# Shortened kernel ends: a split final RMS norm for the last token block, later loads of the mixing constants, and an early activation warm-up

A Trainium2 kernel in raw Bass, reviewed for correctness before it was run.

## The reference

~~~python
import math
import jax, jax.numpy as jnp
from jax import lax
import numpy as np
D_MODEL = 1024
BATCH = 1
SEQ = 2048
DEPTH = 1
PLE_DIM = 256
RWKV_HEADS = 8
RWKV_HEAD_DIM = 64
RWKV_WIDTH = RWKV_HEADS * RWKV_HEAD_DIM
DECAY_LORA = 64
AAA_LORA = 64
MV_LORA = 32
GATE_LORA = 128
LNX_EPS = 64e-5
SWA_Q_HEADS = 8
SWA_KV_HEADS = 2
SWA_HEAD_DIM = 64
SWA_GROUP = SWA_Q_HEADS // SWA_KV_HEADS
SWA_WIDTH = SWA_Q_HEADS * SWA_HEAD_DIM
SWA_KV_WIDTH = SWA_KV_HEADS * SWA_HEAD_DIM
WINDOW = 128
BLOCK = 128
ATTN_SCALE = 1.0 / math.sqrt(SWA_HEAD_DIM)
REL_BUCKETS = 32
REL_MAX_DIST = 128
MIX_WIDTH = RWKV_WIDTH + SWA_WIDTH
D_FF = 4 * D_MODEL
NORM_EPS = 1e-6
RWKV_COLS = 3 * RWKV_WIDTH + DECAY_LORA + AAA_LORA + GATE_LORA
SWA_COLS = SWA_WIDTH + 2 * SWA_KV_WIDTH
IN_COLS = RWKV_COLS + SWA_COLS
kernel_name = "hymba_rwkv7_swa_sink_hybrid"
def rms_norm(x, g):
    xf = x.astype(jnp.float32)
    y = xf * lax.rsqrt(jnp.mean(xf * xf, axis=-1, keepdims=True) + NORM_EPS)
    return (y * g.astype(jnp.float32)).astype(x.dtype)
def token_shift(z, mu):
    prev = jnp.concatenate([jnp.zeros_like(z[:, :1]), z[:, :-1]], axis=1)
    return z + (prev - z) * mu
def t5_causal_bucket(dist):
    max_exact = REL_BUCKETS // 2
    n = jnp.maximum(dist, 0)
    nf = jnp.maximum(n, 1).astype(jnp.float32)
    large = max_exact + (jnp.log(nf / max_exact) / math.log(REL_MAX_DIST / max_exact)
                         * (REL_BUCKETS - max_exact)).astype(jnp.int32)
    large = jnp.minimum(large, REL_BUCKETS - 1)
    return jnp.where(n < max_exact, n, large)
def rwkv7_scan(r, decay, k, v, kk, a):
    def step(state, inp):
        r_t, w_t, k_t, v_t, kk_t, a_t = inp
        sa = jnp.einsum('bhvk,bhk->bhv', state, -kk_t)
        state = (state * w_t[:, :, None, :]
                 + sa[..., None] * (kk_t * a_t)[:, :, None, :]
                 + v_t[..., None] * k_t[:, :, None, :])
        y = jnp.einsum('bhvk,bhk->bhv', state, r_t)
        return state, y
    B, S, H, N = r.shape
    xs = tuple(jnp.swapaxes(t, 0, 1) for t in (r, decay, k, v, kk, a))
    s0 = jnp.zeros((B, H, N, N), jnp.float32)
    _, y = lax.scan(step, s0, xs)
    return jnp.swapaxes(y, 0, 1)
def swa_sink_attention(q, k, v, sinks, rel_bias):
    B, S = q.shape[0], q.shape[1]
    nb = S // BLOCK
    f32 = jnp.float32
    qb = q.astype(f32).reshape(B, nb, BLOCK, SWA_KV_HEADS, SWA_GROUP, SWA_HEAD_DIM)
    kb = k.astype(f32).reshape(B, nb, BLOCK, SWA_KV_HEADS, SWA_HEAD_DIM)
    vb = v.astype(f32).reshape(B, nb, BLOCK, SWA_KV_HEADS, SWA_HEAD_DIM)
    def with_prev(t):
        prev = jnp.concatenate([jnp.zeros_like(t[:, :1]), t[:, :-1]], axis=1)
        return jnp.concatenate([prev, t], axis=2)
    kw, vw = with_prev(kb), with_prev(vb)
    qi = jnp.arange(BLOCK)[:, None] + BLOCK
    ki = jnp.arange(2 * BLOCK)[None, :]
    dist = qi - ki
    blk = jnp.arange(nb)[:, None, None]
    valid = (dist >= 0) & (dist < WINDOW) & (blk * BLOCK + ki[None] - BLOCK >= 0)
    bias = rel_bias.astype(f32)[t5_causal_bucket(dist)]
    bias = jnp.transpose(bias, (2, 0, 1)).reshape(SWA_KV_HEADS, SWA_GROUP, BLOCK, 2 * BLOCK)
    logits = jnp.einsum('bnqhgd,bnkhd->bnhgqk', qb, kw) * ATTN_SCALE + bias
    logits = jnp.where(valid[None, :, None, None], logits, -jnp.inf)
    sink = sinks.astype(f32).reshape(SWA_KV_HEADS, SWA_GROUP)[None, None, :, :, None, None]
    m = jnp.maximum(jnp.max(logits, axis=-1, keepdims=True), sink)
    e = jnp.exp(logits - m)
    probs = e / (jnp.sum(e, axis=-1, keepdims=True) + jnp.exp(sink - m))
    out = jnp.einsum('bnhgqk,bnkhd->bnqhgd', probs, vw)
    return out.reshape(B, S, SWA_WIDTH).astype(q.dtype)
def setup_inputs(seed: int = 0) -> dict:
    key = jax.random.key(seed)
    ks = iter(jax.random.split(key, 40))
    f32 = jnp.float32
    def nrm(shape, scale):
        return jax.random.normal(next(ks), shape, f32) * scale
    def gain(shape):
        return 1.0 + nrm(shape, 0.05)
    L, Lm1 = DEPTH, DEPTH - 1
    return {
        "x": nrm((BATCH, SEQ, D_MODEL), 1.0),
        "p": nrm((DEPTH, BATCH, SEQ, PLE_DIM), 1.0),
        "norm_mix_g": gain((L, D_MODEL)),
        "w_in": nrm((L, D_MODEL, IN_COLS), D_MODEL ** -0.5),
        "mu_shift": jax.random.uniform(next(ks), (L, RWKV_COLS), f32),
        "w0": jax.random.uniform(next(ks), (L, RWKV_WIDTH), f32, -5.0, 0.0),
        "w_up": nrm((L, DECAY_LORA, RWKV_WIDTH), 0.1),
        "a0": nrm((L, RWKV_WIDTH), 0.1),
        "a_up": nrm((L, AAA_LORA, RWKV_WIDTH), 0.5 * AAA_LORA ** -0.5),
        "g_up": nrm((L, GATE_LORA, RWKV_WIDTH), GATE_LORA ** -0.5),
        "vres_down": nrm((Lm1, D_MODEL, MV_LORA), D_MODEL ** -0.5),
        "mu_vres": jax.random.uniform(next(ks), (Lm1, MV_LORA), f32),
        "v0": 1.0 + nrm((Lm1, RWKV_WIDTH), 0.1),
        "vres_up": nrm((Lm1, MV_LORA, RWKV_WIDTH), 0.5 * MV_LORA ** -0.5),
        "k_k": 0.85 + nrm((L, RWKV_WIDTH), 0.05),
        "k_a": 1.0 + nrm((L, RWKV_WIDTH), 0.05),
        "r_k": nrm((L, RWKV_HEADS, RWKV_HEAD_DIM), 0.1),
        "lnx_g": gain((L, RWKV_WIDTH)),
        "lnx_b": nrm((L, RWKV_WIDTH), 0.01),
        "sinks": nrm((L, SWA_Q_HEADS), 1.0),
        "rel_bias": nrm((REL_BUCKETS, SWA_Q_HEADS), 0.5),
        "w_out": nrm((L, MIX_WIDTH, D_MODEL), MIX_WIDTH ** -0.5),
        "norm_mlp_g": gain((L, D_MODEL)),
        "w_ff_up": nrm((L, D_MODEL, D_FF), D_MODEL ** -0.5),
        "w_ff_down": nrm((L, D_FF, D_MODEL), D_FF ** -0.5),
        "ple_proj": nrm((L, PLE_DIM, D_MODEL), PLE_DIM ** -0.5),
        "ple_norm_g": gain((L, D_MODEL)),
        "ple_gate": nrm((L, D_MODEL, D_MODEL), D_MODEL ** -0.5),
        "final_norm_g": gain((D_MODEL,)),
    }
def reference(x, p, norm_mix_g, w_in, mu_shift, w0, w_up, a0, a_up, g_up,
              vres_down, mu_vres, v0, vres_up, k_k, k_a, r_k, lnx_g, lnx_b,
              sinks, rel_bias, w_out, norm_mlp_g, w_ff_up, w_ff_down,
              ple_proj, ple_norm_g, ple_gate, final_norm_g):
    f32 = jnp.float32
    B, S = x.shape[0], x.shape[1]
    H, N = RWKV_HEADS, RWKV_HEAD_DIM
    v_first = None
    for i in range(DEPTH):
        h = rms_norm(x, norm_mix_g[i])
        w_cols = w_in[i]
        if i > 0:
            w_cols = jnp.concatenate([w_cols, vres_down[i - 1]], axis=1)
        z = h @ w_cols
        zs = token_shift(z[..., :RWKV_COLS].astype(f32), mu_shift[i].astype(f32))
        o = np.cumsum([RWKV_WIDTH, RWKV_WIDTH, RWKV_WIDTH, DECAY_LORA, AAA_LORA])
        r, k, v = zs[..., :o[0]], zs[..., o[0]:o[1]], zs[..., o[1]:o[2]]
        xw, xa, xg = zs[..., o[2]:o[3]], zs[..., o[3]:o[4]], zs[..., o[4]:]
        w = -jax.nn.softplus(-(w0[i].astype(f32) + jnp.tanh(xw) @ w_up[i].astype(f32))) - 0.5
        decay = jnp.exp(-jnp.exp(w))
        if i == 0:
            v_first = v
        else:
            zv = token_shift(z[..., IN_COLS:].astype(f32), mu_vres[i - 1].astype(f32))
            v = v + (v_first - v) * jax.nn.sigmoid(v0[i - 1].astype(f32) + zv @ vres_up[i - 1].astype(f32))
        a = jax.nn.sigmoid(a0[i].astype(f32) + xa @ a_up[i].astype(f32))
        g = jax.nn.sigmoid(xg) @ g_up[i].astype(f32)
        kk = (k * k_k[i].astype(f32)).reshape(B, S, H, N)
        kk = kk / jnp.maximum(jnp.linalg.norm(kk, axis=-1, keepdims=True), 1e-12)
        k = k * (1.0 + (a - 1.0) * k_a[i].astype(f32))
        rh, kh, vh = r.reshape(B, S, H, N), k.reshape(B, S, H, N), v.reshape(B, S, H, N)
        y = rwkv7_scan(rh, decay.reshape(B, S, H, N), kh, vh, kk, a.reshape(B, S, H, N))
        ym = jnp.mean(y, axis=-1, keepdims=True)
        yv = jnp.mean(jnp.square(y - ym), axis=-1, keepdims=True)
        y = ((y - ym) * lax.rsqrt(yv + LNX_EPS)).reshape(B, S, RWKV_WIDTH)
        y = (y * lnx_g[i].astype(f32) + lnx_b[i].astype(f32)).reshape(B, S, H, N)
        y = y + jnp.sum(rh * kh * r_k[i].astype(f32), axis=-1, keepdims=True) * vh
        rwkv_out = (y.reshape(B, S, RWKV_WIDTH) * g).astype(x.dtype)
        zq = z[..., RWKV_COLS:RWKV_COLS + SWA_WIDTH].reshape(B, S, SWA_Q_HEADS, SWA_HEAD_DIM)
        zk = z[..., RWKV_COLS + SWA_WIDTH:RWKV_COLS + SWA_WIDTH + SWA_KV_WIDTH].reshape(B, S, SWA_KV_HEADS, SWA_HEAD_DIM)
        zvv = z[..., RWKV_COLS + SWA_WIDTH + SWA_KV_WIDTH:IN_COLS].reshape(B, S, SWA_KV_HEADS, SWA_HEAD_DIM)
        swa_out = swa_sink_attention(zq, zk, zvv, sinks[i], rel_bias)
        x = x + jnp.concatenate([rwkv_out, swa_out], axis=-1) @ w_out[i]
        u = rms_norm(x, norm_mlp_g[i])
        x = x + jnp.square(jax.nn.relu(u @ w_ff_up[i])) @ w_ff_down[i]
        e = rms_norm(p[i] @ ple_proj[i], ple_norm_g[i])
        x = x + e * jax.nn.sigmoid(x @ ple_gate[i])
    return rms_norm(x, final_norm_g)
_drawn_inputs = setup_inputs
def setup_inputs(seed=0):
    import zlib
    import numpy as np
    out = dict(_drawn_inputs(seed))
    spreads = {}
    factors = {'w_up': 3.183,
     'a0': 3.799,
     'k_k': 14.715,
     'k_a': 2.73,
     'lnx_g': 3.455,
     'lnx_b': 30.276,
     'sinks': 8.0,
     'ple_norm_g': 3.36,
     'rel_bias': 3.228}
    for name, (base, spread) in spreads.items():
        noise = np.random.default_rng([zlib.crc32(name.encode()), seed]).standard_normal(out[name].shape)
        drawn = base * np.exp(spread * noise) if base else spread * noise
        out[name] = __import__('jax').numpy.asarray(drawn.astype(out[name].dtype))
    for name, factor in factors.items():
        out[name] = (out[name] * factor).astype(out[name].dtype)
    return out
~~~

## The kernel before

This version passed the check below.

Parts that the change does not touch are left out, as marked.

~~~python
from contextlib import ExitStack
import numpy as np
import concourse.bass as bass
from concourse import mybir
F32 = mybir.dt.float32
F32R = mybir.dt.float32r
ALU = mybir.AluOpType
ACT = mybir.ActivationFunctionType
AX = mybir.AxisListType
P = 128
SEQ, D, PLE, FF = 2048, 1024, 256, 4096
DK = D // P
TILES = SEQ // P
HEADS, HD = 8, 64
RW = HEADS * HD
PAIRS = RW // P
RWT = 14
ZT = 20
CH = 64
BUCKETS = 32
PADC = P
DECAY = float(np.exp(-0.5))
NEG = -1e30
NORM_EPS, LNX_EPS = 1e-6, 64e-5
EXT = 3 * P
HG, HGD = 4, FF // 4
TBK = 512
BLOCKS = SEQ // TBK
TPB = TBK // P
SUB = 32
LEVELS = 5
PV = {}
# ... lines 33 to 37 left out
NPV = _at
CC = {}
# ... lines 40 to 44 left out
NCC = _at
def shape_constants():
# ... lines 47 to 60 left out
    put("chunk_start", np.tile(np.arange(P) % CH != 0, (P, 1)))
# ... lines 62 to 80 left out
class Marks:
    def __init__(self, sem, steps):
        self.sem, self.steps, self.seen = sem, steps, 0
        self.place = {s: i for i, s in enumerate(steps)}
# ... lines 85 to 93 left out
NORM_PE = upto("turn", 4)
NORM_DVE = [f"{s}{j}" for j in range(TPB) for s in ("inv", "xn")] + upto("lo", DK)
NORM_ACT = [f"{s}{j}" for j in range(TPB) for s in ("ss", "rms")] + upto("hi", DK)
PROJ_PE = upto("z", ZT)
PROJ_ACT = upto("copy", ZT)
PROJ_DVE = [f"{s}{f}" for f in range(RWT) for s in ("first", "diff", "zs", "keep")]
MIX_PE = (["keys", "att0", "lora", "norm", "turn0", "pv0", "att1", "spread", "gate", "bonus", "turn1", "pv1", "beta", "alpha", "v",
           "kappa"] + upto("score", 4) + ["av"] + upto("mz", LEVELS)
          + ["q", "b", "uw", "sa0", "grow0", "sa1", "grow1", "y_in", "y", "out"])
MIX_ACT = ["tanh", "sig_g", "kk_sq", "vk", "sw", "av", "exp0", "esink0", "nrm", "pt0", "p_inc", "p_inv", "p_exc", "gate",
           "exp1", "esink1", "pt1", "att", "beta_t", "v_t", "level_mask", "avt", "y_rms"]
MIX_DVE = (["logit0", "max0", "top0", "neg0", "gap0", "den0", "inv0", "probs0", "cum", "ascale", "kk_max", "kk_inv", "kk",
# ... lines 106 to 110 left out
MIX_POOL = ["kk_raw", "cumx", "kmod", "kka", "xt64", "y_sq", "rw_yb", "rw_gate"]
MIX_STEPS = 29
# ... lines 113 to 117 left out
FIN_PE = (each("out", 2, 4) + upto("turn", 4)
          + per_group(lambda g, s: [f"up{g}_{i}" for i in range(8)] if s == "up" else [f"down{g}_{n}_{j}" for n in range(2) for j in range(4)],
                      ["pt"])
          + each("ple", 2, 4) + upto("xt", 4) + each("gate", 2, 4))
FIN_PE.insert(FIN_PE.index("up0_0") + 1, "inv_row")
FIN_ACT = (upto("ss0_", 4) + upto("ss1_", 3) + upto("hi", 4) + ["ss1_3"] + [f"hi{k}" for k in range(4, DK)] + ["rms", "inv_row"]
           + per_group(lambda g, s: [f"{s}{g}_{i}" for i in range(8) for s in ("square", "exact")] if s == "up" else [], upto("p_hi", 2))
           + each("e_copy", 2, 4) + upto("x2_hi", DK) + [f"{s}{j}" for s in ("ess", "erms") for j in range(4)]
           + each("sig", 2, 4))
FIN_DVE = (each("out_add", 2, 4) + upto("lo", 4) + ["ss"] + [f"lo{k}" for k in range(4, DK)] + ["inv"]
           + per_group(lambda g, s: [f"{s}{g}_{i}" for i in range(8) for s in ("relu", "h_lo")] if s == "up"
                       else [f"down_add{g}_{n}_{j}" for n in range(2) for j in range(4)], upto("p_lo", 2))
           + upto("x2_lo", DK) + [f"{s}{j}" for j in range(4) for s in ("einv", "e_norm")]
           + [f"{s}{n}_{j}" for n in range(2) for j in range(4) for s in ("gmul", "x_add")])
LAST_ACT = upto("fss", 4) + upto("frms", 4)
LAST_DVE = [f"{s}{j}" for j in range(4) for s in ("finv", "fout")]
FIN_CHUNKS = 8 + HG * 16 + 2 + 8
BESIDE_PROJ = (3, 4, 4, 5, 7, 8, 10, 13, 14, 14, 14, 15, 17, 19, 21, 22, 24, 25, 26, 27, 27, 27, 27, 28, 28, 29, 29, 31, 31, 32, 34,
               37, 38, 39, 40, 41, 42, 43, 43, 44, 45, 45, 46, 48, 50, 51, 52, 53, 54, 56, 57, 58, 59, 59, 59, 59, 61, 63, 63, 64, 65,
               66, 68, 70, 73, 74, 75, 75, 75, 76, 77, 78, 78, 78, 79, 80, 80, 81, 81, 81, 82, 83, 83, 84, 85, 85, 86, 86, 87, 89, 90,
               92, 93, 95, 97, 98, 98, 99, 100, 103, 104, 105, 106, 107, 108, 109, 110, 111, 112, 114, 115, 115, 117, 119, 119, 119)
BESIDE_FIN = (0, 1, 3, 4, 5, 5, 7, 7, 8, 9, 10, 13, 13, 14, 15, 19, 21, 23, 24, 26, 27, 29, 30, 31, 31, 33, 33, 35, 36, 36, 37, 39,
              40, 41, 43, 44, 46, 47, 47, 48, 50, 50, 51, 52, 53, 55, 56, 57, 58, 60, 62, 65, 66, 66, 67, 67, 69, 69, 70, 71, 74, 74,
              76, 77, 79, 80, 81, 81, 82, 83, 84, 87, 88, 90, 93, 94, 97, 98, 99, 101, 103, 104, 105, 107, 109, 109, 109, 110, 111,
              114, 114, 116, 119, 122, 124, 126, 127, 133, 135, 135, 137, 138, 140, 141, 142, 143, 144, 145, 146, 148, 149, 150, 152,
              152, 156, 156)
def side_by_side(fill, tiles, places):
# ... lines 145 to 167 left out
STAGES = {}
def norm_and_project(nc, x, w_in, params, consts, zT, onehot, rel_bias, skew):
    STAGES["project"] = (w_in, onehot, rel_bias)
def mix_tokens(nc, zT, mixT, params, consts, hrows, sinks, w_up, a_up, g_up, lnx_g, lnx_b, skew, w_out, first_block):
    STAGES["mix"] = (zT, hrows, sinks, w_up, a_up, g_up, lnx_g, lnx_b, skew)
def finish_layer(nc, x, p, mixT, out, params, consts, ple_g, final_g, w_out, w_up, w_down, w_ple, w_gate, first_block):
# ... lines 174 to 176 left out
    with ExitStack() as ctx:
        sb = lambda n, s, d=F32: ctx.enter_context(nc.sbuf_tensor(n, s, d))
        sem = lambda n: ctx.enter_context(nc.semaphore(n))
        ps = ctx.enter_context(nc.psum_tensor("ps", [P, 8, 512], F32))
# ... lines 181 to 241 left out
            sem("ident_in"), sem("relb_one"), sem("ext_ps"), sem("ext_sb"), sem("row_st"), sem("skew_st"), sem("bias_in"), sem("set_up"))
        raw_in = [*raw_in_pair, sem("raw_in2"), sem("raw_in3")]
        w_hi_done, w_lo_done, w_used = sem("w_hi_done"), sem("w_lo_done"), sem("w_used")
        x_tile_in = [sem(f"x_tile_in{j}") for j in range(TPB)]
        z_stored = [sem("z_stored0"), sem("z_stored1")]
        rw_in, qkv_in, rw_stored, att_stored = sem("rw_in"), sem("qkv_in"), sem("rw_stored"), sem("att_stored")
        x_in, p_in, h_in, out_stored = sem("x_in"), sem("p_in"), first_in, sem("out_stored")
        norm_pe, norm_act, norm_dve = Marks(sem("norm_pe"), NORM_PE), Marks(sem("norm_act"), NORM_ACT), Marks(sem("norm_dve"), NORM_DVE)
        proj_pe, proj_act, proj_dve = Marks(sem("proj_pe"), PROJ_PE), Marks(sem("proj_act"), PROJ_ACT), Marks(sem("proj_dve"), PROJ_DVE)
        mix_pe, mix_act, mix_dve, mix_pool = (Marks(sem("mix_pe"), MIX_PE), Marks(sem("mix_act"), MIX_ACT),
                                              Marks(sem("mix_dve"), MIX_DVE), Marks(sem("mix_pool"), MIX_POOL))
        fin_pe, fin_act, fin_dve = Marks(sem("fin_pe"), FIN_PE), Marks(sem("fin_act"), FIN_ACT), Marks(sem("fin_dve"), FIN_DVE)
        last_act, last_dve = Marks(sem("last_act"), LAST_ACT), Marks(sem("last_dve"), LAST_DVE)
        h_act, h_dve = Marks(sem("h_act"), upto("hi", 4)), Marks(sem("h_dve"), upto("lo", 4))
        CONSTS = 7
        proj_chunk = lambda b, f: b * ZT + f
        fin_chunk = lambda b, i: BLOCKS * ZT + b * FIN_CHUNKS + i
        LAST_CHUNK = fin_chunk(BLOCKS - 1, FIN_CHUNKS - 1)
        def weights(n):
            if n < BLOCKS * ZT:
                f = n % ZT
                return [w_in[f // 2][:, :, (f % 2) * P:(f % 2 + 1) * P]]
            i = (n - BLOCKS * ZT) % FIN_CHUNKS
            pairs = lambda w, at: [w[at // 2][:, (at % 2) * 2:(at % 2) * 2 + 2, :]]
            if i < 8:
# ... lines 267 to 279 left out
        with nc.Block() as block:
            @block.sync
            def _(sp):
                def load_weights(n):
# ... lines 284 to 289 left out
                    for c, src in enumerate(parts):
                        dst = raw[:, n % 4, c * width:(c + 1) * width].rearrange("p (k f) -> p k f", k=src.shape[1])
                        sp.dma_start(dst, src).then_inc(raw_in[n % 4], 16)
                def load_x_tiles(b):
                    for j in range(TPB) if b else (0, 2):
                        if b:
                            sp.wait_ge(*norm_dve.done(b - 1, f"xn{j}"))
                        sp.dma_start(xr[:, j, :], x[b * TBK + j * P:b * TBK + (j + 1) * P, :]).then_inc(x_tile_in[j], 16)
                def stored_z(t):
                    for s in range(2):
                        sp.wait_ge(z_stored[s], 16 * (ZT // 2) * (t // TPB + 1))
                def load_qkv(t):
                    stored_z(t)
# ... lines 303 to 356 left out
                def fin(b):
# ... lines 358 to 362 left out
                    for i in range(8):
                        chunk()
                        yield
                        if i == 0:
                            if b:
                                sp.wait_ge(*fin_dve.done(b - 1, "x_add1_3"))
                            else:
                                sp.wait_ge(*norm_dve.done(BLOCKS - 1, "xn3"))
                            sp.dma_start(xr[:, :, :], x[b * TBK:(b + 1) * TBK, :].rearrange("(j p) d -> p j d", p=P)).then_inc(x_in, 16)
                        if i == 5:
                            if b:
# ... lines 374 to 401 left out
                        chunk()
                        yield
                        if i == 0 and b < BLOCKS - 1:
                            load_h(b + 1)
                        if i == 3:
                            sp.wait_ge(*fin_dve.done(b, "e_norm3"))
                            load_gain(final_g)
                        yield
                def load_gain(of):
                    sp.dma_start(gain, of.broadcast_to([P, D])).then_inc(gain_in, 16)
                def store_out(b):
                    for j in range(TPB):
                        sp.wait_ge(*last_dve.done(b, f"fout{j}"))
                        sp.dma_start(out[b * TBK + j * P:b * TBK + (j + 1) * P, :], e[:, j, :]).then_inc(out_stored, 16)
                whole_program(norm, proj, mix, fin)
                store_out(BLOCKS - 1)
                sp.wait_ge(out_stored, 16 * TPB * BLOCKS)
            @block.gpsimd
            def _(pool):
                G = nc.gpsimd
                def low(n):
                    if n > LAST_CHUNK:
                        return
                    pool.wait_ge(w_hi_done, n + 1)
                    G.tensor_tensor(w_lo[:, n % 2, :], raw[:, n % 4, :], w_hi[:, n % 2, :].bitcast(F32), ALU.subtract).then_inc(w_lo_done, 1)
# ... lines 427 to 436 left out
                def mix(t):
                    r, k = zs[:, 0:4, :], zs[:, 4:8, :]
                    for step in range(MIX_STEPS):
# ... lines 440 to 452 left out
                        if step == 16:
                            pool.wait_ge(*mix_dve.done(t, "inv"))
                            G.tensor_tensor(xt64.rearrange("p q (h t) -> p q h t", h=2), xx[:, 1, :, :].unsqueeze(2).broadcast_to([P, HEADS, 2, SUB]),
                                            cst("half_sel").rearrange("p (h t) -> p h t", h=2).unsqueeze(1).broadcast_to([P, HEADS, 2, SUB]),
# ... lines 457 to 461 left out
                        if step == 27:
                            pool.wait_ge(*mix_dve.done(t, "rw"))
                            G.tensor_tensor(rw[:, :, :], rw[:, :, :], yb[:, :, :], ALU.add).then_inc(mix_pool.mark("rw_yb"), 1)
                            pool.wait_ge(*mix_pool.done(t, "rw_yb"))
                            pool.wait_ge(*mix_act.done(t, "gate"))
# ... lines 467 to 503 left out
            def _(pe):
                T = nc.tensor
# ... lines 506 to 891 left out
            def _(act):
                S = nc.scalar
                def high(n):
                    if n > LAST_CHUNK:
                        return
                    act.wait_ge(raw_in[n % 4], landed[n])
                    if n >= 2:
                        act.wait_ge(w_used, n)
                    S.activation(w_hi[:, n % 2, :], raw[:, n % 4, :], ACT.Copy).then_inc(w_hi_done, 1)
                def norm_sums(b, j):
                    act.wait_ge(x_tile_in[j], 16 * (b + 1))
                    if b and j == 0:
                        act.wait_ge(*norm_pe.done(b - 1, "turn3"))
                    S.activation(e[:, j, :], xr[:, j, :], ACT.Square, accum_out=stat[:, 0, j:j + 1]).then_inc(norm_act.mark(f"ss{j}"), 1)
                    act.wait_ge(*norm_act.done(b, f"ss{j}"))
                    S.activation(stat[:, 0, j:j + 1], stat[:, 0, j:j + 1], ACT.Sqrt, scale=1.0 / D, bias=eps[:, 0:1]).then_inc(
                        norm_act.mark(f"rms{j}"), 1)
                def norm_high(b, r):
                    act.wait_ge(*norm_pe.done(b, f"turn{r}"))
                    for k in (2 * r, 2 * r + 1):
                        S.activation(hT[b % 2][0][:, k, :], ps[:, norm_bank(b, k), :], ACT.Copy, scale=gain_of[0][:, k:k + 1]).then_inc(
                            norm_act.mark(f"hi{k}"), 1)
                def split_mix(b, c):
                    if c == 0:
                        act.wait_ge(h_in, 16 * (b + 1))
                    S.activation(h_hi[:, 2 * c:2 * c + 2, :], h_lo[:, 2 * c:2 * c + 2, :].bitcast(F32), ACT.Copy).then_inc(h_act.mark(f"hi{c}"), 1)
                def norm(b):
                    act.wait_ge(set_up, 2)
                    for j in range(TPB):
                        norm_sums(b, j)
                    high(0)
                    act.wait_ge(par_in, 16)
                    for r in range(4):
                        norm_high(b, r)
                    yield
                def bias_rows(f):
                    if f == 1:
                        act.wait_ge(ext_ps, 1)
                        S.activation(ext, ps[0:HEADS, M0, 0:EXT], ACT.Copy).then_inc(ext_sb, 1)
                        act.wait_ge(ext_sb, 1)
                        act.dma_start(bass.AP(skew, 0, [[P * EXT, HEADS], [1, EXT]]), ext).then_inc(row_st, 16)
                    if f == 3:
                        act.wait_ge(row_st, 16)
                        act.dma_start(bass.AP(skew, EXT, [[P * EXT, HEADS], [EXT, P - 1], [1, EXT]]),
                                      bass.AP(skew, 0, [[P * EXT, HEADS], [0, P - 1], [1, EXT]])).then_inc(skew_st, 16)
                    if f == 12:
                        act.wait_ge(skew_st, 16)
                        act.dma_start(bias[:, :, :], bass.AP(skew, P - 1, [[EXT - 1, P], [P * EXT, HEADS], [1, 2 * P]])).then_inc(bias_in, 16)
                def proj(b):
                    for f in range(ZT):
# ... lines 942 to 949 left out
                            elif b:
                                act.wait_ge(*proj_dve.done(b - 1, f"keep{RWT - 2 + f}"))
                            dst = zraw[:, f % 2, 1:TBK + 1]
                        else:
                            act.wait_ge(z_stored[f % 2], 16 * (b * (ZT // 2) + f // 2))
                            dst = tmp[:, f % 2, :]
                        S.activation(dst, ps[:, f % 2, :], ACT.Copy).then_inc(proj_act.mark(f"copy{f}"), 1)
                        if b == BLOCKS - 1 and f >= 18:
                            split_mix(0, 2 * (f - 18))
                            split_mix(0, 2 * (f - 18) + 1)
                        if b == 0:
                            bias_rows(f)
                        yield
                        if b < BLOCKS - 1 and f in (10, 12, 14, 16):
                            norm_high(b + 1, f // 2 - 5)
                            yield
                def mix(t):
                    after = lambda marks, step: act.wait_ge(*marks.done(t, step))
                    if t == 0:
                        act.wait_ge(mix_in_c, 16 * CONSTS)
                        act.wait_ge(set_up, 6)
                    def exps(r):
                        after(mix_dve, f"gap{r}")
                        for i in range(4):
                            o = S.activation(logit[:, i, :], logit[:, i, :], ACT.Exp, bias=neg[:, i:i + 1], accum_out=den[:, i:i + 1])
                        o.then_inc(mix_act.mark(f"exp{r}"), 1)
                        S.activation(esink[:, :], gap[:, :], ACT.Exp).then_inc(mix_act.mark(f"esink{r}"), 1)
                    def copy(step, dst, src, made):
                        after(mix_pe, made)
                        S.activation(dst, src, ACT.Copy).then_inc(mix_act.mark(step), 1)
                    for step in range(MIX_STEPS):
                        if step == 0:
# ... lines 982 to 984 left out
                            after(mix_pool, "kk_raw")
                            S.activation(work[:, T1, :], work[:, KK, :], ACT.Square).then_inc(mix_act.mark("kk_sq"), 1)
                            if t:
                                act.wait_ge(*mix_dve.done(t - 1, "state1"))
# ... lines 989 to 996 left out
                        if step == 2:
                            after(mix_pe, "norm")
                            S.activation(knorm[:, :], ps[:, M3, 0:HEADS], ACT.Sqrt).then_inc(mix_act.mark("nrm"), 1)
                        if step in (3, 7):
                            copy(f"pt{step // 7}", pt.rearrange("p kv b j t -> p kv (b j t)"), ps[:, M1:M3, :], f"turn{step // 7}")
                        if step == 3:
                            after(mix_dve, "cum")
                            S.activation(pp[:, 1, :, :], four(CUM), ACT.Exp, scale=-DECAY).then_inc(mix_act.mark("p_inc"), 1)
                            S.activation(four(PINV), four(CUM), ACT.Exp, scale=DECAY).then_inc(mix_act.mark("p_inv"), 1)
                            after(mix_pool, "cumx")
                            S.activation(pp[:, 0, :, :], four(SW), ACT.Exp, scale=-DECAY).then_inc(mix_act.mark("p_exc"), 1)
                        if step == 5:
                            if t:
# ... lines 1010 to 1026 left out
                def fin(b):
# ... lines 1028 to 1054 left out
                    for r in range(4):
# ... lines 1056 to 1058 left out
                        for k in (2 * r, 2 * r + 1):
                            S.activation(act_hi[:, k, :], ps[:, k % 4, :], ACT.Copy, scale=gain_of[1][:, k:k + 1]).then_inc(fin_act.mark(f"hi{k}"), 1)
                        yield
                    done(fin_dve, "ss")
                    S.activation(stat[:, 5, :], stat[:, 4, :], ACT.Sqrt, scale=1.0 / D, bias=eps[:, 0:1]).then_inc(fin_act.mark("rms"), 1)
                    for g in range(HG):
                        for i in range(8):
                            chunk()
                            yield
                            if g == 0 and i == 0:
                                done(fin_pe, "inv_row")
                                if b:
                                    act.wait_ge(out_stored, 16 * TPB * b)
                                S.activation(inv_row, ps[:, 3, :], ACT.Copy).then_inc(fin_act.mark("inv_row"), 1)
                            done(fin_dve, f"relu{g}_{i}")
                            S.activation(h_hi[:, i, :], tmp[:, i % 2, :], ACT.Square).then_inc(fin_act.mark(f"square{g}_{i}"), 1)
                            S.activation(tmp[:, i % 2, :], tmp[:, i % 2, :], ACT.Square).then_inc(fin_act.mark(f"exact{g}_{i}"), 1)
                            yield
                        if g == HG - 1:
                            done(fin_pe, "pt")
                            for k in range(2):
                                S.activation(act_hi[:, 6 + k, :], ps[:, k, :], ACT.Copy).then_inc(fin_act.mark(f"p_hi{k}"), 1)
                            yield
                        for i in range(8):
# ... lines 1083 to 1085 left out
                    for n in range(2):
                        chunk()
                        yield
                        for j in range(4):
                            done(fin_pe, f"ple{n}_{j}")
                            S.activation(e[:, j, n * 512:(n + 1) * 512], ps[:, j, :], ACT.Copy).then_inc(fin_act.mark(f"e_copy{n}_{j}"), 1)
                        yield
                    for r in range(4):
                        done(fin_pe, f"xt{r}")
                        for k in (2 * r, 2 * r + 1):
                            S.activation(act_hi[:, k, :], ps[:, k % 4, :], ACT.Copy).then_inc(fin_act.mark(f"x2_hi{k}"), 1)
                        yield
                    for i in range(8):
                        chunk()
                        yield
                        if i == 0:
                            for j in range(4):
                                done(fin_act, f"ess{j - 1}" if j else "e_copy1_3")
                                S.activation(junk, e[:, j, :], ACT.Square, accum_out=stat[:, 2, j:j + 1]).then_inc(fin_act.mark(f"ess{j}"), 1)
                            for j in range(4):
                                done(fin_act, f"ess{j}")
                                S.activation(stat[:, 2, j:j + 1], stat[:, 2, j:j + 1], ACT.Sqrt, scale=1.0 / D, bias=eps[:, 0:1]).then_inc(
                                    fin_act.mark(f"erms{j}"), 1)
                        if b < BLOCKS - 1 and i in (4, 5):
                            split_mix(b + 1, 2 * (i - 4))
                            split_mix(b + 1, 2 * (i - 4) + 1)
                        if i % 4 == 3:
                            n = i // 4
                            for j in range(4):
                                done(fin_pe, f"gate{n}_{j}")
                                if n or j >= 2:
                                    done(fin_dve, f"gmul{n if j >= 2 else n - 1}_{(j + 2) % 4}")
                                S.activation(tmp[:, j % 2, :], ps[:, j, :], ACT.Sigmoid).then_inc(fin_act.mark(f"sig{n}_{j}"), 1)
                        yield
                junk = tmp[:, :, :].rearrange("p a t -> p (a t)")
                def last_sum(b, j, to):
                    act.wait_ge(*fin_dve.done(b, f"x_add1_{j}"))
                    S.activation(to, e[:, j, :], ACT.Square, accum_out=stat[:, 3, j:j + 1]).then_inc(last_act.mark(f"fss{j}"), 1)
                def last_rms(b, j):
                    act.wait_ge(*last_act.done(b, f"fss{j}"))
                    S.activation(stat[:, 3, j:j + 1], stat[:, 3, j:j + 1], ACT.Sqrt, scale=1.0 / D, bias=eps[:, 0:1]).then_inc(
                        last_act.mark(f"frms{j}"), 1)
                def last_sums(b, part):
                    act.wait_ge(*fin_dve.done(b, "x_add1_3"))
                    for j in (2 * part, 2 * part + 1):
                        if j:
                            act.wait_ge(*last_act.done(b, f"fss{j - 1}"))
                        last_sum(b, j, junk)
                    if part:
                        for j in range(TPB):
                            last_rms(b, j)
                act.dma_start(con[:, 0:P], consts[:, 0:P]).then_inc(ident_in, 16)
                for j in (1, 3):
                    act.dma_start(xr[:, j, :], x[j * P:(j + 1) * P, :]).then_inc(x_tile_in[j], 16)
                act.dma_start(par[:, :], params).then_inc(par_in, 16)
                act.dma_start(oneh, onehot).then_inc(ext_in, 16)
                act.dma_start(relb[0:BUCKETS, :], rel_bias).then_inc(ext_in, 16)
                for dst, src in ((ones[:, :], hrows), (sink[:, :], sinks.broadcast_to([P, HEADS])),
                                 (lora[0:HD, :], w_lora), (lora[HD:P, :], a_lora), (gup[:, :], g_lora),
                                 (ln[:, 0, :], lnx_g.rearrange("o (f p) -> p (o f)", p=P)), (ln[:, 1, :], lnx_b.rearrange("o (f p) -> p (o f)", p=P))):
                    act.dma_start(dst, src, allow_slow_non_contiguous=True).then_inc(mix_in_c, 16)
                whole_program(norm, proj, mix, fin)
                for j in range(TPB):
                    last_sum(BLOCKS - 1, j, xr[:, j, :])
                for j in range(TPB):
                    last_rms(BLOCKS - 1, j)
            @block.vector
            def _(dve):
                V = nc.vector
                def norm_scale(b, j):
                    dve.wait_ge(*norm_act.done(b, f"rms{j}"))
                    V.reciprocal(stat[:, 0, j:j + 1], stat[:, 0, j:j + 1]).then_inc(norm_dve.mark(f"inv{j}"), 1)
                    dve.wait_ge(*norm_dve.done(b, f"inv{j}"))
                    V.tensor_scalar(e[:, j, :], xr[:, j, :], stat[:, 0, j:j + 1], None, ALU.mult).then_inc(norm_dve.mark(f"xn{j}"), 1)
                def norm_low(b, r):
                    for k in (2 * r, 2 * r + 1):
                        dve.wait_ge(*norm_act.done(b, f"hi{k}"))
                        V.scalar_tensor_tensor(hT[b % 2][1][:, k, :], ps[:, norm_bank(b, k), :], gain_of[0][:, k:k + 1],
                                               hT[b % 2][0][:, k, :].bitcast(F32), ALU.mult, ALU.subtract).then_inc(norm_dve.mark(f"lo{k}"), 1)
                def split_mix(b, c):
                    dve.wait_ge(*h_act.done(b, f"hi{c}"))
                    part = slice(2 * c, 2 * c + 2)
                    V.tensor_tensor(h_lo[:, part, :], h_lo[:, part, :].bitcast(F32), h_hi[:, part, :].bitcast(F32),
                                    ALU.subtract).then_inc(h_dve.mark(f"lo{c}"), 1)
                def norm(b):
                    for j in range(TPB):
                        norm_scale(b, j)
                    dve.wait_ge(par_in, 16)
                    for r in range(4):
                        norm_low(b, r)
                    V.tensor_scalar(omka[:, :], col("k_a"), -1.0, 1.0, ALU.mult, ALU.add).then_inc(set_up, 1)
                    yield
                def proj(b):
                    for f in range(ZT):
# ... lines 1180 to 1182 left out
                        if f < RWT:
                            now, before = zraw[:, f % 2, 1:TBK + 1], zraw[:, f % 2, 0:TBK]
                            if b == 0 and f == 0:
                                dve.wait_ge(set_up, 3)
                            if f >= 2:
                                dve.wait_ge(*proj_dve.done(b, f"keep{f - 2}"))
                            elif b:
                                dve.wait_ge(*proj_dve.done(b - 1, f"keep{RWT - 2 + f}"))
                            V.tensor_copy(zraw[:, f % 2, 0:1], edge[:, f:f + 1]).then_inc(proj_dve.mark(f"first{f}"), 1)
                            dve.wait_ge(*proj_act.done(b, f"copy{f}"))
                            dve.wait_ge(*proj_dve.done(b, f"first{f}"))
                            if b or f >= 2:
                                dve.wait_ge(z_stored[f % 2], 16 * (b * (ZT // 2) + f // 2))
                            V.tensor_tensor(tmp[:, f % 2, :], before, now, ALU.subtract).then_inc(proj_dve.mark(f"diff{f}"), 1)
                            dve.wait_ge(*proj_dve.done(b, f"diff{f}"))
                            V.scalar_tensor_tensor(tmp[:, f % 2, :], tmp[:, f % 2, :], col("mu")[:, f:f + 1], now, ALU.mult, ALU.add).then_inc(
                                proj_dve.mark(f"zs{f}"), 1)
                            V.tensor_copy(edge[:, f:f + 1], zraw[:, f % 2, TBK:TBK + 1]).then_inc(proj_dve.mark(f"keep{f}"), 1)
# ... lines 1201 to 1394 left out
                def fin(b):
# ... lines 1396 to 1410 left out
                    for r in range(4):
                        if r == 2:
                            done(fin_act, "ss1_3")
                            V.tensor_tensor(stat[:, 4, :], stat[:, 4, :], stat[:, 5, :], ALU.add).then_inc(fin_dve.mark("ss"), 1)
                        for k in (2 * r, 2 * r + 1):
                            done(fin_act, f"hi{k}")
# ... lines 1417 to 1419 left out
                    done(fin_act, "rms")
                    V.reciprocal(stat[:, 1, :], stat[:, 5, :]).then_inc(fin_dve.mark("inv"), 1)
                    for g in range(HG):
                        for i in range(8):
# ... lines 1424 to 1439 left out
                        for n in range(2):
                            for c in range(4):
                                yield
                                if c == 3:
                                    for j in range(4):
                                        done(fin_pe, f"down{g}_{n}_{j}")
                                        V.tensor_tensor(xr[:, j, half(n)], ps[:, j, :], xr[:, j, half(n)], ALU.add).then_inc(
                                            fin_dve.mark(f"down_add{g}_{n}_{j}"), 1)
                                yield
# ... lines 1449 to 1457 left out
                    for i in range(8):
                        yield
                        if i == 1:
                            dve.wait_ge(gain_in, 16 * (2 * b + 1))
                            for j in range(4):
                                done(fin_act, f"erms{j}")
                                V.reciprocal(stat[:, 2, j:j + 1], stat[:, 2, j:j + 1]).then_inc(fin_dve.mark(f"einv{j}"), 1)
                                done(fin_dve, f"einv{j}")
                                V.scalar_tensor_tensor(e[:, j, :], e[:, j, :], stat[:, 2, j:j + 1], gain, ALU.mult, ALU.mult).then_inc(
                                    fin_dve.mark(f"e_norm{j}"), 1)
                        if b < BLOCKS - 1 and i in (4, 5):
                            split_mix(b + 1, 2 * (i - 4))
                            split_mix(b + 1, 2 * (i - 4) + 1)
                        if i % 4 == 3:
                            n = i // 4
                            for j in range(4):
                                done(fin_act, f"sig{n}_{j}")
                                done(fin_dve, f"e_norm{j}")
                                V.tensor_tensor(e[:, j, half(n)], tmp[:, j % 2, :], e[:, j, half(n)], ALU.mult).then_inc(fin_dve.mark(f"gmul{n}_{j}"), 1)
                                done(fin_dve, f"gmul{n}_{j}")
                                V.tensor_tensor(e[:, j, half(n)], e[:, j, half(n)], xr[:, j, half(n)], ALU.add).then_inc(fin_dve.mark(f"x_add{n}_{j}"), 1)
                        yield
                def last_scale(b, j):
                    dve.wait_ge(gain_in, 16 * (2 * b + 2))
                    dve.wait_ge(*last_act.done(b, f"frms{j}"))
                    V.reciprocal(stat[:, 3, j:j + 1], stat[:, 3, j:j + 1]).then_inc(last_dve.mark(f"finv{j}"), 1)
                    dve.wait_ge(*last_dve.done(b, f"finv{j}"))
                    V.scalar_tensor_tensor(e[:, j, :], e[:, j, :], stat[:, 3, j:j + 1], gain, ALU.mult, ALU.mult).then_inc(
                        last_dve.mark(f"fout{j}"), 1)
                V.memset(att_mem[BUCKETS:BUCKETS + 1, 2 * EXT:2 * EXT + HEADS], 1.0).then_inc(relb_one, 1)
                V.memset(eps[:, :], NORM_EPS).then_inc(set_up, 1)
                V.memset(lnx_eps[:, :], LNX_EPS).then_inc(set_up, 1)
                V.memset(edge[:, :], 0.0).then_inc(set_up, 1)
                V.memset(state[:, :, :, :], 0.0).then_inc(set_up, 1)
                V.memset(kvT[:, :, 0:P], 0.0).then_inc(set_up, 1)
                whole_program(norm, proj, mix, fin)
                for j in range(TPB):
                    last_scale(BLOCKS - 1, j)
def pack(inputs):
    f = lambda n: np.ascontiguousarray(inputs[n])
    per_feature = lambda a: np.asarray(a).reshape(-1, P).T
    q = np.arange(RW).reshape(2, PAIRS, HD).transpose(1, 0, 2).reshape(-1)
    cols = np.concatenate([np.arange(RWT * P), RWT * P + q, np.arange((RWT + PAIRS) * P, ZT * P)])
    rows = np.concatenate([np.arange(RW), RW + q])
    chunks = lambda w, n, c, k: np.asarray(w).reshape(c, k, P, n, -1).transpose(3, 0, 2, 1, 4).reshape(n * c, P, k, -1)
    up = f("w_ff_up")[0]
    down = f("w_ff_down")[0]
    a = {
        "x": f("x")[0], "p": f("p")[0, 0],
        "params": np.concatenate([per_feature(inputs[n]) for n in
# ... lines 1508 to 1521 left out
def build(nc, t, out):
    zT = nc.dram_tensor("zT", [ZT, P, PADC + SEQ], F32, kind="Internal")
    mixT = nc.dram_tensor("mixT", [2 * PAIRS, P, SEQ], F32, kind="Internal")
    skew = nc.dram_tensor("skew", [HEADS * P * EXT + P], F32, kind="Internal")
    norm_and_project(nc, t["x"], t["w_in"], t["params"], t["consts"], zT, t["onehot"], t["rel_bias"], skew)
    with ExitStack() as ctx:
        first_block = (ctx.enter_context(nc.sbuf_tensor("wraw_f", [P, 2, 4, 512], F32)),
                       ctx.enter_context(nc.sbuf_tensor("stage_f", [P, 4, D], F32)),
                       [ctx.enter_context(nc.semaphore(f"raw_in{s}_f")) for s in range(2)],
                       ctx.enter_context(nc.semaphore("first_mix_in_f")))
# ... lines 1532 to 1535 left out
def kernel(**inputs):
# ... lines 1537 to 1540 left out
    t = {k[3:]: nc.dram_tensor(k, v.shape, mybir.dt.from_np(v.dtype), kind="ExternalInput").ap() for k, v in arrays.items()}
    out = nc.dram_tensor("out_y", (SEQ, D), F32, kind="ExternalOutput").ap()
# ... lines 1543 to 1546 left out
~~~

## The change

The change trims both ends of the kernel. At the start, a tiny Sqrt touches the activation table early, the first weight split moves between the row sums, and the seven mixing-constant loads move from the prologue into the first projection block.
At the end, the last block's final norm is split by column half. The left half's sum of squares and gain product are computed while the second gate half is still being multiplied. The tail then needs only the right half's sum, one Sqrt with the left sum as bias, and a scaling shared between ScalarE (left) and VectorE (right).

~~~diff
--- before.py
+++ after.py
@@ -128,8 +128,10 @@
            + per_group(lambda g, s: [f"{s}{g}_{i}" for i in range(8) for s in ("relu", "h_lo")] if s == "up"
                        else [f"down_add{g}_{n}_{j}" for n in range(2) for j in range(4)], upto("p_lo", 2))
            + upto("x2_lo", DK) + [f"{s}{j}" for j in range(4) for s in ("einv", "e_norm")]
            + [f"{s}{n}_{j}" for n in range(2) for j in range(4) for s in ("gmul", "x_add")])
+END_ACT = upto("sum0_", 4) + ["sum1_0", "rms0"] + [f"{s}{j - (s == 'left')}" for j in range(1, 4) for s in ("sum1_", "rms", "left")] + ["left3"]
+END_DVE = upto("gained", 4) + ["rest"] + [f"{s}{j}" for j in range(4) for s in ("inv", "right")]
 LAST_ACT = upto("fss", 4) + upto("frms", 4)
 LAST_DVE = [f"{s}{j}" for j in range(4) for s in ("finv", "fout")]
 FIN_CHUNKS = 8 + HG * 16 + 2 + 8
 BESIDE_PROJ = (3, 4, 4, 5, 7, 8, 10, 13, 14, 14, 14, 15, 17, 19, 21, 22, 24, 25, 26, 27, 27, 27, 27, 28, 28, 29, 29, 31, 31, 32, 34,
@@ -250,8 +252,9 @@
         proj_pe, proj_act, proj_dve = Marks(sem("proj_pe"), PROJ_PE), Marks(sem("proj_act"), PROJ_ACT), Marks(sem("proj_dve"), PROJ_DVE)
         mix_pe, mix_act, mix_dve, mix_pool = (Marks(sem("mix_pe"), MIX_PE), Marks(sem("mix_act"), MIX_ACT),
                                               Marks(sem("mix_dve"), MIX_DVE), Marks(sem("mix_pool"), MIX_POOL))
         fin_pe, fin_act, fin_dve = Marks(sem("fin_pe"), FIN_PE), Marks(sem("fin_act"), FIN_ACT), Marks(sem("fin_dve"), FIN_DVE)
+        end_act, end_dve = Marks(sem("end_act"), END_ACT), Marks(sem("end_dve"), END_DVE)
         last_act, last_dve = Marks(sem("last_act"), LAST_ACT), Marks(sem("last_dve"), LAST_DVE)
         h_act, h_dve = Marks(sem("h_act"), upto("hi", 4)), Marks(sem("h_dve"), upto("lo", 4))
         CONSTS = 7
         proj_chunk = lambda b, f: b * ZT + f
@@ -410,9 +413,13 @@
                 def load_gain(of):
                     sp.dma_start(gain, of.broadcast_to([P, D])).then_inc(gain_in, 16)
                 def store_out(b):
                     for j in range(TPB):
-                        sp.wait_ge(*last_dve.done(b, f"fout{j}"))
+                        if b < BLOCKS - 1:
+                            sp.wait_ge(*last_dve.done(b, f"fout{j}"))
+                        else:
+                            sp.wait_ge(*end_act.done(0, f"left{j}"))
+                            sp.wait_ge(*end_dve.done(0, f"right{j}"))
                         sp.dma_start(out[b * TBK + j * P:b * TBK + (j + 1) * P, :], e[:, j, :]).then_inc(out_stored, 16)
                 whole_program(norm, proj, mix, fin)
                 store_out(BLOCKS - 1)
                 sp.wait_ge(out_stored, 16 * TPB * BLOCKS)
@@ -918,9 +925,10 @@
                 def norm(b):
                     act.wait_ge(set_up, 2)
                     for j in range(TPB):
                         norm_sums(b, j)
-                    high(0)
+                        if j == 1:
+                            high(0)
                     act.wait_ge(par_in, 16)
                     for r in range(4):
                         norm_high(b, r)
                     yield
@@ -958,8 +966,11 @@
                             split_mix(0, 2 * (f - 18))
                             split_mix(0, 2 * (f - 18) + 1)
                         if b == 0:
                             bias_rows(f)
+                            if f >= 4 and f - 4 < CONSTS:
+                                dst, src = mix_consts[f - 4]
+                                act.dma_start(dst, src, allow_slow_non_contiguous=True).then_inc(mix_in_c, 16)
                         yield
                         if b < BLOCKS - 1 and f in (10, 12, 14, 16):
                             norm_high(b + 1, f // 2 - 5)
                             yield
@@ -1108,8 +1119,11 @@
                                     fin_act.mark(f"erms{j}"), 1)
                         if b < BLOCKS - 1 and i in (4, 5):
                             split_mix(b + 1, 2 * (i - 4))
                             split_mix(b + 1, 2 * (i - 4) + 1)
+                        if b == BLOCKS - 1 and i == 5:
+                            for j in range(TPB):
+                                end_sum(j, 0)
                         if i % 4 == 3:
                             n = i // 4
                             for j in range(4):
                                 done(fin_pe, f"gate{n}_{j}")
@@ -1117,8 +1131,16 @@
                                     done(fin_dve, f"gmul{n if j >= 2 else n - 1}_{(j + 2) % 4}")
                                 S.activation(tmp[:, j % 2, :], ps[:, j, :], ACT.Sigmoid).then_inc(fin_act.mark(f"sig{n}_{j}"), 1)
                         yield
                 junk = tmp[:, :, :].rearrange("p a t -> p (a t)")
+                def end_sum(j, n):
+                    act.wait_ge(*fin_dve.done(BLOCKS - 1, f"x_add{n}_{j}"))
+                    S.activation(qT[:, :, :].rearrange("p f t -> p (f t)"), e[:, j, n * 512:(n + 1) * 512], ACT.Square,
+                                 accum_out=stat[:, 3 + n, j:j + 1]).then_inc(end_act.mark(f"sum{n}_{j}"), 1)
+                def end_left(j):
+                    act.wait_ge(*end_dve.done(0, f"inv{j}"))
+                    act.wait_ge(*end_dve.done(0, f"gained{j}"))
+                    S.activation(e[:, j, 0:512], xr[:, j, 0:512], ACT.Copy, scale=stat[:, 3, j:j + 1]).then_inc(end_act.mark(f"left{j}"), 1)
                 def last_sum(b, j, to):
                     act.wait_ge(*fin_dve.done(b, f"x_add1_{j}"))
                     S.activation(to, e[:, j, :], ACT.Square, accum_out=stat[:, 3, j:j + 1]).then_inc(last_act.mark(f"fss{j}"), 1)
                 def last_rms(b, j):
@@ -1139,17 +1161,23 @@
                     act.dma_start(xr[:, j, :], x[j * P:(j + 1) * P, :]).then_inc(x_tile_in[j], 16)
                 act.dma_start(par[:, :], params).then_inc(par_in, 16)
                 act.dma_start(oneh, onehot).then_inc(ext_in, 16)
                 act.dma_start(relb[0:BUCKETS, :], rel_bias).then_inc(ext_in, 16)
-                for dst, src in ((ones[:, :], hrows), (sink[:, :], sinks.broadcast_to([P, HEADS])),
-                                 (lora[0:HD, :], w_lora), (lora[HD:P, :], a_lora), (gup[:, :], g_lora),
-                                 (ln[:, 0, :], lnx_g.rearrange("o (f p) -> p (o f)", p=P)), (ln[:, 1, :], lnx_b.rearrange("o (f p) -> p (o f)", p=P))):
-                    act.dma_start(dst, src, allow_slow_non_contiguous=True).then_inc(mix_in_c, 16)
+                mix_consts = ((ones[:, :], hrows), (sink[:, :], sinks.broadcast_to([P, HEADS])),
+                              (lora[0:HD, :], w_lora), (lora[HD:P, :], a_lora), (gup[:, :], g_lora),
+                              (ln[:, 0, :], lnx_g.rearrange("o (f p) -> p (o f)", p=P)), (ln[:, 1, :], lnx_b.rearrange("o (f p) -> p (o f)", p=P)))
+                act.wait_ge(set_up, 1)
+                S.activation(stat[:, 3, 0:1], eps[:, :], ACT.Sqrt)
                 whole_program(norm, proj, mix, fin)
                 for j in range(TPB):
-                    last_sum(BLOCKS - 1, j, xr[:, j, :])
-                for j in range(TPB):
-                    last_rms(BLOCKS - 1, j)
+                    end_sum(j, 1)
+                    act.wait_ge(*end_act.done(0, f"sum1_{j}"))
+                    act.wait_ge(*end_dve.done(0, "rest"))
+                    S.activation(stat[:, 3, j:j + 1], stat[:, 4, j:j + 1], ACT.Sqrt, scale=1.0 / D, bias=stat[:, 5, j:j + 1]).then_inc(
+                        end_act.mark(f"rms{j}"), 1)
+                    if j:
+                        end_left(j - 1)
+                end_left(TPB - 1)
             @block.vector
             def _(dve):
                 V = nc.vector
                 def norm_scale(b, j):
@@ -1467,8 +1495,16 @@
                                     fin_dve.mark(f"e_norm{j}"), 1)
                         if b < BLOCKS - 1 and i in (4, 5):
                             split_mix(b + 1, 2 * (i - 4))
                             split_mix(b + 1, 2 * (i - 4) + 1)
+                        if b == BLOCKS - 1 and i == 5:
+                            dve.wait_ge(gain_in, 16 * (2 * b + 2))
+                            for j in range(4):
+                                done(fin_dve, f"x_add0_{j}")
+                                V.tensor_tensor(xr[:, j, 0:512], e[:, j, 0:512], gain[:, 0:512], ALU.mult).then_inc(end_dve.mark(f"gained{j}"), 1)
+                        if b == BLOCKS - 1 and i == 6:
+                            dve.wait_ge(*end_act.done(0, "sum0_3"))
+                            V.tensor_scalar(stat[:, 5, :], stat[:, 3, :], 1.0 / D, NORM_EPS, ALU.mult, ALU.add).then_inc(end_dve.mark("rest"), 1)
                         if i % 4 == 3:
                             n = i // 4
                             for j in range(4):
                                 done(fin_act, f"sig{n}_{j}")
@@ -1491,9 +1527,13 @@
                 V.memset(state[:, :, :, :], 0.0).then_inc(set_up, 1)
                 V.memset(kvT[:, :, 0:P], 0.0).then_inc(set_up, 1)
                 whole_program(norm, proj, mix, fin)
                 for j in range(TPB):
-                    last_scale(BLOCKS - 1, j)
+                    dve.wait_ge(*end_act.done(0, f"rms{j}"))
+                    V.reciprocal(stat[:, 3, j:j + 1], stat[:, 3, j:j + 1]).then_inc(end_dve.mark(f"inv{j}"), 1)
+                    dve.wait_ge(*end_dve.done(0, f"inv{j}"))
+                    V.scalar_tensor_tensor(e[:, j, 512:], e[:, j, 512:], stat[:, 3, j:j + 1], gain[:, 512:], ALU.mult, ALU.mult).then_inc(
+                        end_dve.mark(f"right{j}"), 1)
 def pack(inputs):
     f = lambda n: np.ascontiguousarray(inputs[n])
     per_feature = lambda a: np.asarray(a).reshape(-1, P).T
     q = np.arange(RW).reshape(2, PAIRS, HD).transpose(1, 0, 2).reshape(-1)
~~~

## The check

The check is the build for the chip, then a run in the instruction-level simulator with its race detector on. The run must end, and the outputs must be finite and agree with the reference within bounds. The ways it can end:

A. it passes
B. a data race: two accesses to the same memory (SBUF, PSUM or DRAM) that nothing orders, a PSUM bank conflict among them
C. a semaphore race: a wait that different increments can meet, or an increment or clear that is not ordered with a wait and can change what the wait sees
D. deadlock or hang: instructions wait on each other for ever, whether the build finds the cycle, the simulator stops, or the run times out
E. NaN or inf turns up in an output or on the way
F. wrong values: finite, but they differ from the reference by more than the check allows
G. a read of memory that was never written or still holds another tile's data, or an access out of bounds
H. the build refuses the kernel: no space, an operand or instruction that the hardware rules do not allow, or a check of the builder such as low-precision accumulation
I. the chip stops the program with an error

## The review, before the run

**Mark order and counts.** `END_ACT` expands to sum0_0..3, sum1_0, rms0, then (sum1_j, rms_j, left_{j-1}) for j=1..3, then left3. That is 16 entries, and the code issues them in that order. `END_DVE` is gained0..3, rest, then inv_j/right_j, 13 entries, also in issue order. Each semaphore has one producing engine and every wait uses trip 0. `last_act` and `last_dve` now serve blocks 0..2 only, and `store_out` branches to match.

**Constants.** `f - 4` runs 0..6 in block 0 only, so seven DMAs raise `mix_in_c` to 16*7 = `16 * CONSTS`. `mix(0)` on ScalarE waits for that total and appears to follow `proj(0)`. `mix_consts` is bound before `whole_program` runs. Reusing the name `dst` is harmless, because the copy was already issued.

**Warm-up.** `set_up >= 1` is met by the `eps` memset, the first VectorE increment on it. The write to `stat[:, 3, 0:1]` carries no increment. ScalarE later waits on its own norm marks many times before row 3 is written again.

**`high(0)`.** It waits only for the first weight chunk's DMA. Nothing visible makes that DMA depend on the later row sums.

**Statistics rows.** Row 3 was last used by `last_scale(2, j)`; `x_add0_j` of block 3 comes later on VectorE and orders `sum0_j` after it. Rows 4 and 5 are free once `inv` has been taken early in `fin`. `rest` waits for `sum0_3`. `rms_j` waits for both `sum1_j` and `rest`, so overwriting row 3 is safe.

**`xr` and `e`.** `gained_j` overwrites `xr[:, j, 0:512]` after `x_add0_j`, its last reader; the PE transposes are ordered earlier through x2_hi/x2_lo. `left_j` waits for `inv_j` and `gained_j`. `right_j` follows `rms_j`, hence `sum1_j`. The store waits for both halves.

**Gain and deadlock.** `final_g` is loaded after `e_norm3`, at SP step 3. VectorE waits for the eighth gain load at step 5. `sum0` needs x_add0 from step 3, `rest` needs `sum0_3` from step 5, and sig1 comes at step 7. No cycle is visible.

**Numerics.** sqrt(sum1/D + (sum0/D + eps)) is the full-row RMS, and x·gain·inv equals x·inv·gain up to rounding.

**`qT` as scratch.** No mixing runs beside the last `fin`, and ScalarE waited for PE marks later than the last attention reads, so the old use is finished. Its definition is not shown; 4×128 columns would fit the 512 results.

**Least trusted place: the step-5 loop `for j in range(TPB): end_sum(j, 0)`.** All four Square activations write the same 512 columns of `qT`. The only wait in `end_sum` is `fin_dve.done(BLOCKS - 1, f"x_add{n}_{j}")`. x_add0_1 does not depend on `sum0_0`, so no semaphore says the first `qT` write has finished before the second starts.

The older code guards exactly this pattern. The ess loop has `done(fin_act, f"ess{j - 1}" if j else "e_copy1_3")`, and `last_sums` has `act.wait_ge(*last_act.done(b, f"fss{j - 1}"))`. Since the accumulator columns differ, for j above 0 those waits can only protect the shared junk buffer. The replaced tail wrote to a distinct `xr[:, j, :]` per j. In the new tail `sum1_j` is awaited each trip, and `sum0_3` to `sum1_0` is ordered through `rest` and x_add1_0. Only the sum0 writes are bare.

The Trainium skill's PSUM page says ScalarE's queue is strict FIFO, and the discarded values cannot hurt the result. The VectorE page of the Trainium skill says same-engine program order does not by itself make a read-after-write safe. A detector that orders writes only by completion would report write-after-write on `qT`. The counter-evidence is that in this kernel one same-engine write-after-read passes without a wait (`square` then `exact` on `tmp`), so engine order may excuse this pair.

Chances: A 39, B 50, C 2, D 3, E 1, F 2, G 1, H 2, I 0.

Forecast: B

## The result

The version failed with a data race.

~~~text
RaceCondition: Single-core race (core 0)
WRITE(qT) without proper synchronization with prior op WRITE(qT) which is Activation instruction #1630, but this WRITE is only synchronized with Activation instructions through #1628.
Prior Instruction I-25145 : ACT Activation wait:S[fin_dve]>=578 out=[dt.float32@qT_set:[[512, 128], [1, 512]], dt.float32@stat_set+12:[[24, 128], [1, 1]]] in=[dt.float32@stage_f_set:[[4096, 128], [1, 512]], 0, 1, 0] func=ActivationFunctionType.Square  update:S[end_act]++1
Current Instruction I-25147 : ACT Activation wait:S[fin_dve]>=580 out=[dt.float32@qT_set:[[512, 128], [1, 512]], dt.float32@stat_set+13:[[24, 128], [1, 1]]] in=[dt.float32@stage_f_set+1024:[[4096, 128], [1, 512]], 0, 1, 0] func=ActivationFunctionType.Square  update:S[end_act]++1
~~~

## The repair

A later version passed the same check. Against the failing version:

~~~diff
--- before.py
+++ after.py
@@ -1128,19 +1128,19 @@
                             for j in range(4):
                                 done(fin_pe, f"gate{n}_{j}")
                                 if n or j >= 2:
                                     done(fin_dve, f"gmul{n if j >= 2 else n - 1}_{(j + 2) % 4}")
                                 S.activation(tmp[:, j % 2, :], ps[:, j, :], ACT.Sigmoid).then_inc(fin_act.mark(f"sig{n}_{j}"), 1)
                         yield
                 junk = tmp[:, :, :].rearrange("p a t -> p (a t)")
                 def end_sum(j, n):
                     act.wait_ge(*fin_dve.done(BLOCKS - 1, f"x_add{n}_{j}"))
-                    S.activation(qT[:, :, :].rearrange("p f t -> p (f t)"), e[:, j, n * 512:(n + 1) * 512], ACT.Square,
+                    S.activation(work[:, 4 * n + j, :] if 4 * n + j < 7 else kappa_t[:, :], e[:, j, n * 512:(n + 1) * 512], ACT.Square,
                                  accum_out=stat[:, 3 + n, j:j + 1]).then_inc(end_act.mark(f"sum{n}_{j}"), 1)
                 def end_left(j):
                     act.wait_ge(*end_dve.done(0, f"inv{j}"))
                     act.wait_ge(*end_dve.done(0, f"gained{j}"))
                     S.activation(e[:, j, 0:512], xr[:, j, 0:512], ACT.Copy, scale=stat[:, 3, j:j + 1]).then_inc(end_act.mark(f"left{j}"), 1)
                 def last_sum(b, j, to):
                     act.wait_ge(*fin_dve.done(b, f"x_add1_{j}"))
                     S.activation(to, e[:, j, :], ACT.Square, accum_out=stat[:, 3, j:j + 1]).then_inc(last_act.mark(f"fss{j}"), 1)
                 def last_rms(b, j):
~~~

## Why

**The fault.** In the last block, at step 5 of the final eight-step loop, ScalarE runs `end_sum(j, 0)` for j = 0..3. Each call issues one Square whose main output is `qT[:, :, :].rearrange("p f t -> p (f t)")`, the same 512 columns every time. Only the accumulator column `stat[:, 3 + n, j:j + 1]` differs. The single wait in the call is `act.wait_ge(*fin_dve.done(BLOCKS - 1, f"x_add{n}_{j}"))`.

**Matching the message to trips.** `stat` has 24 elements per partition, six rows of four, so offset 12 is row 3 column 0 and offset 13 is row 3 column 1. The inputs start at 0 and 1024, which are `e[:, 0, 0:512]` and `e[:, 1, 0:512]`. The two instructions are therefore sum0_0 and sum0_1.

The waits agree. If `per_group` yields each group once, `FIN_DVE` holds 18 + 64 + 32 + 2 + 8 + 8 + 16 = 148 marks. Three blocks make 444. In the fourth, x_add0_0 is mark 18 + 98 + 8 + 8 + 2 = 134, giving 578. x_add0_1 is two marks later, giving 580.

**Why nothing orders the pair.** x_add0_1 is issued by VectorE at step 3 and depends on sig0_1, e_norm1 and gmul0_1. None of these depends on sum0_0. The only early VectorE wait on these sums is `dve.wait_ge(*end_act.done(0, "sum0_3"))` at step 6, after all four x_add0 marks. `fin_dve` can stand at 580 before sum0_0 has started. sum0_0 does increment `end_act`, but ScalarE does not wait on that mark before sum0_1. The detector therefore places the second write's synchronisation at Activation #1628, short of #1630, and reports write after write on `qT`.

**The other sums, by reading.** sum0_1 to sum0_2 and sum0_2 to sum0_3 have the same gap; the run stopped at the first pair. sum0_3 to sum1_0 is ordered, because VectorE waits for `sum0_3` before `rest`, and x_add1_0 comes later on VectorE. In the tail, `act.wait_ge(*end_act.done(0, f"sum1_{j}"))` precedes the next `end_sum`.

**The repair.** One line changes: the output becomes `work[:, 4 * n + j, :] if 4 * n + j < 7 else kappa_t[:, :]`. Indices 0..3 serve the left sums, 4..6 three of the right sums, and index 7 goes to `kappa_t`. No two of the eight Squares share a destination, so the conflict is gone rather than hidden. By the ordering above, only the separate rows for n = 0 were needed for this race; the separate places for n = 1 cover pairs that were already ordered.

The repair leaves the marks, the waits, the `stat` rows, the warm-up Sqrt, the moved constant loads and the early `high(0)` unchanged. The later version passed with them, so none of them had to change to clear the failure.

**An alternative, not run.** Before the Square, wait for `end_act.done(0, f"sum0_{j - 1}")` when j is above 0. This is the form used in `last_sums`. It would put a completion wait between the left sums, which the repair avoids.

**Not settled.** The evidence does not show which instruction #1628 is. The definitions of `qT`, `work` and `kappa_t` are left out. That `work` and `kappa_t` are idle by then rests on the repaired version passing. That version no longer writes `qT` here, so for `qT` there is only the failing run's report, which names no earlier use of it.

## On a chip

Most likely only the checker objects, although no chip run is shown. The Squares written to `qT` are discarded, nothing in the code shown reads `qT` afterwards, and the sums that matter go to separate `stat` columns, so even overlapping writes would spoil only scratch. The Trainium skill's page "PSUM — Partial Sum Buffer" also gives ScalarE a strict first-in, first-out queue, which makes a mix-up between the two less likely still.

## The review in hindsight

The review was right in both place and letter. The deciding step was to ask what the existing waits in the ess loop and in `last_sums` protect. With different accumulator columns, for j above 0 "those waits can only protect the shared junk buffer", and `end_sum` has a shared buffer without such a wait. It also separated the bare sum0 writes from the ordered sum1 writes correctly, and the message names sum0_0 and sum0_1.

One weakness lies in the counter-evidence that kept A at 39. The pair "`square` then `exact` on `tmp`" is a read followed by a write, with no earlier ScalarE write to that buffer in the pair. It says nothing about two writes to the same bytes. The ess loop and `last_sums` are write-after-write precedents on the same engine, both with a wait, and they deserved more weight.

## What to carry to other kernels

When an activation is kept only for its accumulator, its main output is still a write that the race detector tracks. If several such instructions share one scratch buffer, look for a wait on the previous one's own completion; a wait on each one's input does not by itself order them, even on one engine. When a change replaces separate scratch places or drops an existing wait between such sums, ask what that wait guarded. Separate scratch places remove the conflict between the sums without a wait, as in the repair here, but check that each place is itself idle by then.
